# A change to a kernel

A Trainium2 kernel in Tile. Each change is traced through the code before it is run; then its result is given, and at the end why.

## The inputs

From the reference program:

~~~python
D_MODEL = 1024
BATCH = 1
SEQ = 512
DEPTH = 1
MEM_LEN = 256
HG_HEADS = 4
HG_KEY_DIM = 128
HG_VAL_DIM = 128
HG_CHUNK = 64
HG_QK = HG_HEADS * HG_KEY_DIM
HG_V = HG_HEADS * HG_VAL_DIM
SB_HEADS = 8
SB_HEAD_DIM = 64
SB_W = SB_HEADS * SB_HEAD_DIM
SB_BLOCK = 128
XA_HEADS = 4
XA_HEAD_DIM = D_MODEL // XA_HEADS
XA_W = XA_HEADS * XA_HEAD_DIM
N_GROUPS = 4
EXPERTS_PER_GROUP = 4
N_EXPERTS = N_GROUPS * EXPERTS_PER_GROUP
TOP_K_INNER = 2
EXPERT_FF = 512
IN_SPLITS = (HG_QK, HG_QK, HG_V, HG_V, SB_W, SB_W, SB_W, D_MODEL, D_MODEL)
N_IN = HG_QK * 2 + HG_V * 2 + SB_W * 3 + D_MODEL * 2
LN_EPS = 1e-5
RMS_EPS = 1e-6
DN_ALPHA = (2 * DEPTH) ** 0.25
DN_BETA = (8 * DEPTH) ** -0.25
kernel_name = "hybrid_hgrn2_stickbreaking_hmoe_deepnorm"
_drawn_inputs = setup_inputs
def setup_inputs(seed: int = 0) -> dict:
    key = jax.random.key(seed)
    ks = jax.random.split(key, 32)
    f32 = jnp.float32
    def nrm(k, shape, scale):
        return jax.random.normal(k, shape, f32) * scale
    def gain(k, shape):
        return jnp.ones(shape, f32) + 0.02 * jax.random.normal(k, shape, f32)
    return {
        "x": nrm(ks[0], (BATCH, SEQ, D_MODEL), 1.0),
        "mem": nrm(ks[1], (BATCH, MEM_LEN, D_MODEL), 1.0),
        "ln_in_g": gain(ks[2], (D_MODEL,)),
        "ln_in_b": nrm(ks[3], (D_MODEL,), 0.02),
        "w_in": nrm(ks[4], (DEPTH, D_MODEL, N_IN), D_MODEL ** -0.5),
        "hg_lb_logits": nrm(ks[5], (DEPTH + 1, HG_QK), 0.1),
        "hg_norm_g": gain(ks[6], (DEPTH, HG_VAL_DIM)),
        "w_branch_a": nrm(ks[7], (DEPTH, HG_V, D_MODEL), HG_V ** -0.5 * DN_BETA),
        "w_branch_b": nrm(ks[8], (DEPTH, SB_W, D_MODEL), SB_W ** -0.5 * DN_BETA),
        "w_mix_out": nrm(ks[9], (DEPTH, D_MODEL, D_MODEL), D_MODEL ** -0.5 * DN_BETA),
        "ln1_g": gain(ks[10], (DEPTH, D_MODEL)),
        "ln1_b": nrm(ks[11], (DEPTH, D_MODEL), 0.02),
        "xa_wq": nrm(ks[12], (DEPTH, D_MODEL, XA_W), D_MODEL ** -0.5),
        "xa_wk": nrm(ks[13], (DEPTH, D_MODEL, XA_W), D_MODEL ** -0.5),
        "xa_wv": nrm(ks[14], (DEPTH, D_MODEL, XA_W), D_MODEL ** -0.5 * DN_BETA),
        "xa_wo": nrm(ks[15], (DEPTH, XA_W, D_MODEL), XA_W ** -0.5 * DN_BETA),
        "ln2_g": gain(ks[16], (DEPTH, D_MODEL)),
        "ln2_b": nrm(ks[17], (DEPTH, D_MODEL), 0.02),
        "router_wg": nrm(ks[18], (DEPTH, D_MODEL, N_GROUPS), D_MODEL ** -0.5),
        "router_bg": nrm(ks[19], (DEPTH, N_GROUPS), 0.01),
        "router_we": nrm(ks[20], (DEPTH, D_MODEL, N_EXPERTS), D_MODEL ** -0.5),
        "router_be": nrm(ks[21], (DEPTH, N_EXPERTS), 0.01),
        "moe_w1": nrm(ks[22], (DEPTH, N_EXPERTS, D_MODEL, EXPERT_FF), D_MODEL ** -0.5),
        "moe_w3": nrm(ks[23], (DEPTH, N_EXPERTS, D_MODEL, EXPERT_FF), D_MODEL ** -0.5),
        "moe_w2": nrm(ks[24], (DEPTH, N_EXPERTS, EXPERT_FF, D_MODEL), EXPERT_FF ** -0.5 * DN_BETA),
        "ln3_g": gain(ks[25], (DEPTH, D_MODEL)),
        "ln3_b": nrm(ks[26], (DEPTH, D_MODEL), 0.02),
    }
def setup_inputs(seed=0):
    import zlib
    import numpy as np
    out = dict(_drawn_inputs(seed))
    spreads = {}
    factors = {'hg_lb_logits': 4.735,
     'hg_norm_g': 27.669,
     'router_bg': 22.019,
     'router_be': 34.094,
     'ln3_g': 21.811,
     'ln3_b': 21.869}
    for name, (base, spread) in spreads.items():
        noise = np.random.default_rng([zlib.crc32(name.encode()), seed]).standard_normal(out[name].shape)
        drawn = base * np.exp(spread * noise) if base else spread * noise
        out[name] = __import__('jax').numpy.asarray(drawn.astype(out[name].dtype))
    for name, factor in factors.items():
        out[name] = (out[name] * factor).astype(out[name].dtype)
    return out
~~~

## The kernel

This version passes the check below. Parts that the changes do not touch are left out, as marked.

~~~python
from contextlib import ExitStack
import concourse.bass as bass
import concourse.tile as tile
from concourse import mybir
from concourse._compat import with_exitstack
F32 = mybir.dt.float32
F32R = mybir.dt.float32r
BF = mybir.dt.bfloat16
I8 = mybir.dt.int8
I32 = mybir.dt.int32
AF = mybir.ActivationFunctionType
ALU = mybir.AluOpType
AX = mybir.AxisListType
P = 128
T = 512
NT = 4
D = 1024
ALPHA = 2.0 ** 0.25
WARM = 14
class Weights:
    def __init__(self, nc, ahead):
        self.nc, self.ahead = nc, ahead
        self.other = ()
        self.src, self.raw_free, self.raw, self.parts = [], [], {}, {}
        self.out_free, self.own = [], {}
        self.loaded = self.split = 0
        self.limit = 1 << 30
    def add(self, ap):
        self.src.append(ap)
        return len(self.src) - 1
    def buffers(self, raw=(), out=()):
        self.raw_free += raw
        self.out_free += out
        self.load()
    def load(self):
        while self.raw_free and self.loaded < len(self.src):
            ap, buf = self.src[self.loaded], self.raw_free.pop(0)
# ... lines 38 to 40 left out
    def prepare(self, upto):
        while self.split <= min(upto, self.limit, len(self.src) - 1):
# ... lines 43 to 45 left out
            hi, lo = self.own[j] = self.out_free.pop(0)
            raw = self.raw.pop(j)
            self.nc.scalar.copy(hi, raw)
            eng = self.nc.gpsimd if j in self.other else self.nc.vector
            eng.tensor_tensor(lo, raw, hi.bitcast(F32), op=ALU.subtract)
            n = self.src[j].shape[-1]
            self.parts[j] = tuple(a.rearrange("p (k n) -> p k n", n=n) for a in (hi, lo))
            self.split += 1
            self.raw_free.append(raw)
# ... lines 55 to 58 left out
    def done(self, j):
        del self.parts[j]
        self.out_free.append(self.own.pop(j))
@with_exitstack
def tile_kernel(ctx, tc, x, mem, ln_in_g, ln_in_b, w_in, hg_lb_logits, hg_norm_g, w_branch_a, w_branch_b,
                w_mix_out, ln1_g, ln1_b, xa_wq, xa_wk, xa_wv, xa_wo, ln2_g, ln2_b,
                router_wg, router_bg, router_we, router_be, moe_w1, moe_w3, moe_w2, ln3_g, ln3_b, out):
    nc = tc.nc
    ctx.enter_context(tc.manual_schedule())
    pp = ctx.enter_context(tc.tile_pool(name="pp", bufs=1))
    ps = ctx.enter_context(tc.tile_pool(name="ps", bufs=4, space=bass.MemoryType.PSUM))
# ... lines 70 to 72 left out
    W = Weights(nc, 2)
    def block(w, c0, nk):
        return [W.add(w[2 * q * P:(2 * q + 2) * P, c0:c0 + 512].rearrange("(k p) n -> p k n", p=P))
# ... lines 76 to 84 left out
    q_v.append(block(xa_wv, 512, 8))
    q_wo = [block(xa_wo, c, 8) for c in (0, 512)]
    q_w1, q_w3, q_w2 = {}, {}, {}
    for e in range(17):
        if e < 16:
            q_w1[e], q_w3[e] = block(moe_w1[0, e], 0, 8), block(moe_w3[0, e], 0, 8)
        if e > 0:
            q_w2[e - 1] = [W.add(moe_w2[0, e - 1, k * P:(k + 1) * P].rearrange("(k p) n -> p k n", p=P))
                           for k in range(4)]
    def acc():
        return ps.tile([P, 512], F32, tag="acc", name=nc.get_next_instruction_name() + "_acc")
    def msp():
        return ps.tile([P, 512], F32, tag="ms", name=nc.get_next_instruction_name() + "_ms")
    def slot(i, shape, dt=F32, name=None):
        return pp.tile(shape, dt, tag=f"slot{i}", name=name)
    def work(name, shape, dt=F32, bufs=2):
        return pp.tile(shape, dt, tag=name, bufs=bufs, name=nc.get_next_instruction_name() + name)
    xres = pp.tile([P, NT, D], F32, name="xres")
    nc.sync.dma_start(xres[:, 0], x[0:P])
    def row_bcast(ap, n):
        return bass.AP(tensor=ap.tensor, offset=ap.offset, ap=[[0, P], [1, n]])
    gb_in = pp.tile([P, 2, D], F32, tag="gb", name="gb_in")
    for i, v in enumerate((ln_in_g, ln_in_b)):
        nc.sync.dma_start(gb_in[:, i], row_bcast(v, D))
    def load_gb(g, b):
        t = pp.tile([P, 2, D], F32, tag="gb", name=nc.get_next_instruction_name() + "gb")
        nc.gpsimd.dma_start(t[:, 0], row_bcast(g, D))
        nc.gpsimd.dma_start(t[:, 1], row_bcast(b, D))
        return t[:, 0], t[:, 1]
    raws = pp.tile([P, 4, 1024], F32, name="raws")
    outs = pp.tile([P, 4, 2, 1024], F32R, name="outs")
    W.buffers([raws[:, i] for i in range(2)], [(outs[:, i, 0], outs[:, i, 1]) for i in range(4)])
    nc.sync.dma_start(xres[:, 1], x[P:2 * P])
    W.buffers([raws[:, i] for i in (2, 3)])
    for t in (2, 3):
        nc.sync.dma_start(xres[:, t], x[t * P:(t + 1) * P])
    ident = pp.tile([P, P], F32, name="ident")
# ... lines 122 to 124 left out
    mhalf = pp.tile([P, 16], F32, name="mhalf")
# ... lines 126 to 130 left out
    def split(hi, lo, src):
        nc.scalar.copy(hi, src)
        nc.vector.tensor_tensor(lo, src, hi.bitcast(F32), op=ALU.subtract)
# ... lines 134 to 143 left out
    def begin(gen, wait=0):
        side.append([gen, wait])
# ... lines 146 to 150 left out
    def half_stats(xt, st, i):
        nc.vector.bn_stats(st[:, i], xt[:, i * 512:(i + 1) * 512])
    def ln_stats(xt, st=None):
        if st is None:
            st = work("bnst", [P, 2, 6])
            half_stats(xt, st, 0)
        half_stats(xt, st, 1)
        mv = work("bnmv", [P, 4], bufs=4)
        nc.vector.bn_aggr(mv[:, 0:2], st.rearrange("p a b -> p (a b)"))
# ... lines 160 to 167 left out
    def transposed(xt, hi, lo, t, nk=8, reverse=False):
        for q in range(nk // 4):
            p = msp()
# ... lines 171 to 175 left out
            split(hi[q][:, :, t * P:(t + 1) * P], lo[q][:, :, t * P:(t + 1) * P], pv)
# ... lines 177 to 180 left out
    def natural(qs, xh, xl, evac, tiles=range(NT), before=None):
        accs = [acc() for t in tiles]
        for qi, j in enumerate(qs):
            if before:
                before(qi)
            w = W.get(j)
# ... lines 187 to 191 left out
            W.done(j)
    def natural_major(qss, xh, xl, evac, before=None):
        for t in range(NT):
            if before:
                before(t)
            for c, qs in enumerate(qss):
                a = acc()
                for qi, j in enumerate(qs):
                    piece(a, qi, len(qs), W.get(j), lambda k: xh(k, t), lambda k: xl(k, t))
                    if t == NT - 1:
                        W.done(j)
# ... lines 203 to 205 left out
    def trans(qs, xh, xl, evac, n=T):
        accs = [acc() for m in range(4)]
        for qi, j in enumerate(qs):
            wh, wl = W.get(j)
            for m, a in enumerate(accs):
# ... lines 211 to 217 left out
            W.done(j)
    def trans_major(qs, xh, xl, evac):
        ws = [W.get(j) for j in qs]
        for m in range(4):
            a = acc()
            for qi, (wh, wl) in enumerate(ws):
# ... lines 224 to 229 left out
        for j in qs:
            W.done(j)
    hTh = [slot(i, [P, 4, T], F32R, name=f"hTh{i}") for i in (0, 1)]
    hTl = [slot(i + 2, [P, 4, T], F32R, name=f"hTl{i}") for i in (0, 1)]
    def cols(ts):
        return lambda k, t: ts[k // 4][:, k % 4, t * P:(t + 1) * P]
    def rows(ts):
# ... lines 237 to 249 stand in the diff
        nc.gpsimd.tensor_scalar(sm[:, 5:6], sm[:, 3:4], sm[:, 4:5], 1.0 / D, op0=ALU.add, op1=ALU.mult)
        nc.gpsimd.tensor_scalar(sm[:, 6:7], sm[:, 5:6], 1e-5, None, op0=ALU.add)
        rsqrt(sm[:, 7:8], sm[:, 6:7])
    def act_normalise(xt, sm, gb):
        nc.vector.scalar_tensor_tensor(xt, xt, sm[:, 2:3], gb[0], op0=ALU.add, op1=ALU.mult)
        nc.vector.scalar_tensor_tensor(xt, xt, sm[:, 7:8], gb[1], op0=ALU.mult, op1=ALU.add)
    def entry():
        gb = gb_in[:, 0], gb_in[:, 1]
        W.prepare(q_i[0])
        transposed(xres[:, 0], hTh, hTl, 0)
        W.prepare(q_i[1])
        mv = ln_stats(xres[:, 1])
        W.prepare(q_i[3])
        normalise(xres[:, 1], mv, gb)
        sm = act_mean(xres[:, 2])
        yield 4
        transposed(xres[:, 1], hTh, hTl, 1, reverse=True)
        act_std(xres[:, 2], sm)
        act_normalise(xres[:, 2], sm, gb)
        sm = act_mean(xres[:, 3])
        act_std(xres[:, 3], sm)
        yield 3
        transposed(xres[:, 2], hTh, hTl, 2)
        act_normalise(xres[:, 3], sm, gb)
        yield 4
        transposed(xres[:, 3], hTh, hTl, 3, reverse=True)
    warm = msp()
    for i in range(WARM):
        nc.tensor.matmul(warm[:, 0:P], ident, ident, start=True, stop=True)
    layer_norm(xres[:, 0], (gb_in[:, 0], gb_in[:, 1]))
    lbl = pp.tile([P, 2, 4], F32, name="lbl")
    for r in range(2):
        nc.gpsimd.dma_start(lbl[:, r], hg_lb_logits[r].rearrange("(h p) -> p h", p=P))
    normg = pp.tile([P, P], F32, name="normg")
    nc.gpsimd.dma_start(normg, row_bcast(hg_norm_g, P))
# ... lines 285 to 287 left out
    masks = pp.tile([P, 2, 7, 64], I8, name="masks")
# ... lines 289 to 298 left out
    lb = pp.tile([P, 8], F32, name="lb")
    lbm = pp.tile([P, 4], F32, name="lbm")
# ... lines 301 to 306 left out
    nc.vector.tensor_scalar(lb[:, 4:8], lb[:, 0:4], -1.0, 1.0, op0=ALU.mult, op1=ALU.add)
    FF = slot(5, [P, 4, T], name="hgF")
    K = slot(7, [P, 4, T], name="hgK")
# ... lines 310 to 323 stand in the diff
    tots = slot(6, [P, 2048], name="hgtot")
    tot = {1: FF.rearrange("p h t -> p (h t)")}
    o_ = 0
    for lv in range(1, 8):
        n = 2048 >> lv
# ... lines 329 to 334 stand in the diff
        for h in range(4):
            p = msp()
            for c in range(4):
                s = slice(c * P, (c + 1) * P)
# ... lines 339 to 344 left out
        def strided(x, offset, dims):
            x = x[:, 0:1]
            return bass.AP(tensor=x.tensor, offset=x.offset + offset, ap=[list(x.ap[0])] + dims)
# ... lines 348 to 354 stand in the diff
                    nc.scalar.copy(keys[r].rearrange("p v (b u i) -> p v b u i", u=2, i=m)[:, :, :, w],
                                   kv[:, :, w, :, w])
            yield 2
            for r in range(2):
                p = msp()
                for hh in range(2):
                    for c in range(2):
                        qs = Q[:, 2 * r + hh, 2 * c * P:(2 * c + 2) * P]
                        nc.tensor.matmul(p[:, (2 * hh + c) * P:(2 * hh + c + 1) * P],
                                         keys[r][:, 2 * hh + c],
# ... lines 365 to 383 left out
        tc_ = pp.tile([P, 16], F32, name="tchunk")
# ... lines 385 to 389 left out
        for c in range(4):
            s = slice(c * P, (c + 1) * P)
            if c < 3:
# ... lines 393 to 399 stand in the diff
                hs = slice(h * P, (h + 1) * P)
                nc.tensor.matmul(o[:, hs], ST[:, h, c], V[:, c, hs], start=True, stop=c == 0)
                if c:
                    nc.tensor.matmul(o[:, hs], Q[:, h, s], S[:, hs], start=False, stop=True)
            yield 1
            if c < 3:
                dsp = msp()
# ... lines 407 to 413 stand in the diff
                        nc.vector.tensor_copy(S2[:, hs], dsp[:, hs])
                    else:
# ... lines 416 to 428 stand in the diff
            yield 4
            transposed(on, [oTa_h], [oTa_l], c, nk=4)
            yield 1
    begin(hgrn())
    QS = slot(11, [P, 4, T], name="sbQ")
# ... lines 434 to 440 stand in the diff
                                normg[:, None, :].to_broadcast([P, 4, P]), op=ALU.mult)
    natural(q_g, cols(hTh), cols(hTl), ev_g)
    trans(q_qs, rows(hTh), rows(hTl), lambda m, a: nc.scalar.copy(QS[:, m], a))
    trans(q_ks, rows(hTh), rows(hTl), lambda m, a: nc.scalar.copy(KS[:, m], a))
    natural(q_vs, cols(hTh), cols(hTl), lambda t, a: nc.scalar.copy(VS[:, t], a))
    Y = [pp.tile([P, 4, T], F32, tag="gb", name="ya0"), None]
    trans(q_ga[0], rows(hTh), rows(hTl), lambda m, a: nc.scalar.activation(Y[0][:, m], a, AF.Sigmoid))
# ... lines 448 to 451 left out
    sbk = pp.tile([P, 2, T + 1], F32, name="sbk")
    def stick():
        items = [(pr, e, b) for pr in range(4) for e in range(2) for b in range(4)]
        AT, wts, o = {}, {}, {}
        def weights(pr, e, b):
            es = slice(64 * e, 64 * e + 64)
            n = (b + 1) * P
# ... lines 459 to 467 stand in the diff
            nc.scalar.activation(kt[:, ev], zt[:, ev], AF.Sigmoid, scale=-0.125)
            if b > 0:
                nc.scalar.activation(kt[:, od], zt[:, od, ::-1], AF.Sigmoid, scale=-0.125)
# ... lines 471 to 474 left out
            nc.gpsimd.affine_select(be[:, d], be[:, d], pattern=[[2 * w - 1, P]], compare_op=ALU.is_gt, fill=0.0,
                                    base=0, channel_multiplier=1 - 2 * w)
            nc.vector.tensor_tensor_scan(rest[:, :n][:, ::-1], kp[:, n:0:-1], kp[:, n:0:-1], 1.0, ALU.mult,
# ... lines 478 to 481 left out
            wts[pr, e, b] = be
        def turn(pr, e, b):
            if b == 0:
                AT[pr, e] = slot((4, 7)[e], [P, 4, T], name=f"sbAT{pr}{e}")
            be = wts.pop((pr, e, b))
            n = (b + 1) * P
            tp = msp()
            for j in range(b + 1):
                nc.tensor.transpose(tp[:, j * P:(j + 1) * P], be[:, j * P:(j + 1) * P], ident)
            nc.scalar.copy(AT[pr, e][:, :b + 1, b * P:n], tp[:, :n].rearrange("p (j n) -> p j n", n=P))
        def values(pr, e):
            h = 2 * pr + e
            es = slice(64 * e, 64 * e + 64)
            if e == 0:
                o[pr] = msp()
# ... lines 497 to 512 left out
    trans(q_ga[1], rows(hTh), rows(hTl), lambda m, a: nc.scalar.activation(Y[1][:, m], a, AF.Sigmoid))
    for cb in range(2):
        trans(q_ba[cb], lambda k: oTa_h[:, k], lambda k: oTa_l[:, k],
              lambda m, a: nc.vector.tensor_tensor(Y[cb][:, m], Y[cb][:, m], a, op=ALU.mult))
    gt = [slot(5 + cb, [P, 4, T], name=f"gateb{cb}") for cb in range(2)]
# ... lines 518 to 523 stand in the diff
    nc.gpsimd.dma_start(memt, mem.rearrange("(t p) d -> p t d", p=P))
    def turned(o, i):
        o, i = (x.rearrange("p (c w n) -> p c w n", w=2, n=P) for x in (o, i))
        return (o[:, :, 0], i[:, :, 0]), (o[:, :, 1], i[:, :, 1, ::-1])
    for cb in range(2):
        def ev_b(m, a):
# ... lines 530 to 532 left out
            for (hi, x), (lo, _) in zip(turned(mTh[cb][:, m], g), turned(mTl[cb][:, m], g)):
                split(hi, lo, x)
        trans_major(q_bb[cb], lambda k: oTb_h[:, k], lambda k: oTb_l[:, k], ev_b)
    gb1 = load_gb(ln1_g, ln1_b)
    def residual(cb):
        def ev(t, a):
            s = xres[:, t, cb * 512:(cb + 1) * 512]
            nc.vector.scalar_tensor_tensor(s, s, ALPHA, a, op0=ALU.mult, op1=ALU.add)
# ... lines 541 to 551 left out
    def ev_mix1(c, t, a):
        residual(1)(t, a)
        layer_norm(xres[:, t], gb1)
# ... lines 555 to 559 left out
    def x1_side():
        yield 8
        for t in range(NT):
            transposed(xres[:, t], x1h, x1l, t)
# ... lines 564 to 576 left out
    def project_q(hp):
# ... lines 578 to 582 left out
        trans(q_xq[hp], rows(x1h), rows(x1l), ev_q)
    PT = {}
    xt, ex = {}, {}
    def scores(h, tp):
        s = msp()
        for u in range(2):
            t = 2 * tp + u
            for kk in range(2):
                mm3(s[:, u * 256:(u + 1) * 256], qT[h][:, 0, kk, t * P:(t + 1) * P],
                    qT[h][:, 1, kk, t * P:(t + 1) * P], KX[h // 2][:, 0, h % 2 * 2 + kk],
                    KX[h // 2][:, 1, h % 2 * 2 + kk], kk == 0, kk == 1)
# ... lines 594 to 600 stand in the diff
                                 accum_out=mx[:, 4 + u:5 + u])
        nc.vector.reciprocal(mx[:, 6:8], mx[:, 4:6])
        for u in range(2):
            us = slice(u * 256, (u + 1) * 256)
            nc.vector.tensor_scalar(x[:, us], x[:, us], mx[:, 6 + u:7 + u], None, op0=ALU.mult)
    def turn(h, tp):
        if tp == 0:
            xt[h] = [msp(), msp()]
        x = ex.pop((h, tp))
        for u in range(2):
            t = 2 * tp + u
            for mc in range(2):
                nc.tensor.transpose(xt[h][mc][:, t * P:(t + 1) * P], x[:, u * 256 + mc * P:u * 256 + (mc + 1) * P],
                                    ident)
# ... lines 615 to 622 stand in the diff
        o = msp()
        cs = slice(h % 2 * 256 + vc * P, h % 2 * 256 + (vc + 1) * P)
        for mc in range(2):
            mm3(o, VX[h // 2][:, 0, mc, cs], VX[h // 2][:, 1, mc, cs], *PT[h][mc], mc == 0, mc == 1)
# ... lines 627 to 633 left out
    def ring(tags):
        for i in tags:
            r = slot(i, [P, 2, D], name=f"ring{i}")
            rings[i] = [r[:, 0], r[:, 1]]
            W.buffers(rings[i])
    rings, attended = {}, []
    def cross_start():
        for h, part in ((0, scores), (0, turn), (1, scores)):
            for tp in range(2):
                part(h, tp)
                yield 2
    def cross_rest():
        for h, part in ((0, attend), (1, turn), (2, scores), (1, attend), (2, turn), (3, scores), (2, attend),
# ... lines 647 to 650 left out
            if part is attend:
                attended.append(h)
# ... lines 653 to 656 left out
    rw = pp.tile([P, 8, 20], F32, name="rw")
    nc.gpsimd.dma_start(rw[:, :, 0:4], router_wg[0].rearrange("(k p) n -> p k n", p=P))
    nc.gpsimd.dma_start(rw[:, :, 4:20], router_we[0].rearrange("(k p) n -> p k n", p=P))
    rbias = pp.tile([P, 20], F32, name="rbias")
    nc.gpsimd.dma_start(rbias[:, 0:4], row_bcast(router_bg, 4))
    nc.gpsimd.dma_start(rbias[:, 4:20], row_bcast(router_be, 16))
    gb_p = pp.tile([P, 2, 8], F32, name="gb_p")
    for i, v in enumerate((ln2_g, ln2_b)):
# ... lines 665 to 675 left out
    st2 = pp.tile([P, NT, 2, 6], F32, name="st2")
    def ev_wo0(t, a):
        residual(0)(t, a)
        half_stats(xres[:, t], st2[:, t], 0)
# ... lines 680 to 686 stand in the diff
        yield 2
        p = msp()
        for k in range(8):
            nc.tensor.matmul(p[:, 0:40], ones, wgb[:, k].rearrange("p a n -> p (a n)"), start=k == 0, stop=k == 7)
        nc.vector.tensor_scalar(rcon[:, 0], p[:, 0:20], -1.0, None, op0=ALU.mult)
        nc.vector.tensor_tensor(rcon[:, 1], p[:, 20:40], rbias, op=ALU.add)
    def before_wo(qi):
        while qi not in attended:
# ... lines 695 to 707 stand in the diff
        for d in shape:
            n *= d
        w = n if dt != BF else n // 2
# ... lines 711 to 719 left out
    slots_b = take([P], BF)
    nc.gpsimd.iota(slots_b, pattern=[[1, P]], base=1, channel_multiplier=0, allow_small_or_imprecise_dtypes=True)
    ones_b = take([P], BF)
    nc.gpsimd.memset(ones_b, 1.0)
    tri_b = take([P], BF)
# ... lines 725 to 731 left out
    x2T = {}
    x2d = tc.dram_tile([T, D], F32, name="x2d")
    NE = 16
    Mb = take([NT, NE], BF)
# ... lines 736 to 738 left out
    C = take([5, 2, NT, NE], BF)
    gates = take([3, 2, NT])
    logits = take([NT, 5, 4])
# ... lines 742 to 754 stand in the diff
            rtp[t] = msp()
        for k in range(4 * q, 4 * q + 4):
            nc.tensor.matmul(rtp[t][:, 0:20], x2T[t, q][:, k % 4], wgb[:, k, 0], start=k == 0, stop=k == 7)
    def route_x2(t, eng):
# ... lines 759 to 766 stand in the diff
        nc.vector.scalar_tensor_tensor(L, rcon[:, 0], mv[:, 0:1], rtp[t][:, 0:20], op0=ALU.mult, op1=ALU.add)
        nc.vector.scalar_tensor_tensor(L, L, mv[:, 3:4], rcon[:, 1], op0=ALU.mult, op1=ALU.add)
    def experts(x):
        return x.rearrange("p t (j k) -> p t j k", k=4)
# ... lines 771 to 777 stand in the diff
            if i < 3:
                nc.vector.tensor_tensor(A[:, :, :, i, i + 1:4], L[:, :, :, i + 1:4],
                                        L[:, :, :, i:i + 1].to_broadcast([P, n, 5, 3 - i]), op=ALU.is_gt)
        nc.vector.tensor_reduce(R.rearrange("p t j i -> p (t j i)"), A.rearrange("p t j i k -> p (t j i) k"),
# ... lines 782 to 787 left out
    def route_place(ts):
        p = msp()
# ... lines 790 to 811 left out
    def gather0(t, q):
        if t == 0:
            xg0.append(acc())
        for k in range(4):
            c = (4 * q + k) * P
            nc.tensor.matmul(xg0[q][:, k * P:(k + 1) * P], xres[:, t, c:c + P], oh0[:, t],
                             start=t == 0 and k == 0, stop=t == NT - 1 and k == 3)
    def sums(o, items):
        for i, (r, t, k) in enumerate(items):
# ... lines 821 to 861 left out
    gparts = take([3, 2 * NT], BF)
    all_rt = [(r, t) for t in range(NT) for r in range(2)]
    def gather(e):
        nc.gpsimd.indirect_dma_start(out=xy, out_offset=None, in_=x2d[:, :],
# ... lines 866 to 872 left out
    def route_second(t):
# ... lines 874 to 879 left out
        if t > 0:
            ts = slice(t // 2 * 2, t + 1)
# ... lines 882 to 893 left out
    def ev_wo(c, t, a):
        residual(1)(t, a)
        mvs[t] = ln_stats(xres[:, t], st2[:, t])
        if t == 1:
            extra = slot(t, [P, 2, D], F32R, name="extra")
            W.buffers((), [(extra[:, 0], extra[:, 1])])
        elif t < NT - 1:
            ring([t])
        if t == 2:
            W.limit = q_w1[0][1]
# ... lines 904 to 917 left out
    W.limit, W.ahead = len(W.src), 4
    W.prepare(q_w1[0][3])
# ... lines 920 to 923 left out
    xt, gb, mv = xres[:, t], gb2, mvs[t]
    nc.vector.scalar_tensor_tensor(xt, xt, mv[:, 0:1], gb[0], op0=ALU.subtract, op1=ALU.mult)
    route_logits(t)
    route_choose(slice(t, t + 1))
    nc.vector.scalar_tensor_tensor(xt, xt, mv[:, 3:4], gb[1], op0=ALU.mult, op1=ALU.add)
    nc.scalar.dma_start(x2d[t * P:(t + 1) * P], xt)
    route_place(slice(t, t + 1))
    gather0(3, 0)
    gather0(3, 1)
    W.limit, W.ahead = len(W.src), 4
    W.prepare(q_w1[0][1])
# ... lines 935 to 941 stand in the diff
    f1, c1 = fl.rearrange("p a b -> p (a b)"), cum.rearrange("p a b -> p (a b)")
    def count_tokens():
        p = counts[0] = msp()
        for t in range(NT):
            nc.tensor.matmul(p[:, 0:NE], ones_b, Mb[:, t], start=t == 0, stop=t == NT - 1)
    counts = [None]
    def count_blocks():
        nc.vector.tensor_tensor(fl, counts[0][:, 0:NE, None].to_broadcast([P, NE, 3]), bv, op=ALU.is_gt)
        nc.vector.tensor_reduce(cum[:, 0, 0:1], f1, op=ALU.add, axis=AX.X)
# ... lines 951 to 958 stand in the diff
        for i, v in enumerate((ev, bv)):
            nc.vector.tensor_tensor(w, hit, v.rearrange("p a b -> p (a b)")[:, None, :].to_broadcast([P, 8, 48]),
                                    op=ALU.mult)
# ... lines 962 to 968 left out
    def scatter(y, idx):
        nc.gpsimd.indirect_dma_start(out=yd[:, :], out_offset=bass.IndirectOffsetOnAxis(ap=idx, axis=0),
                                     in_=y, in_offset=None, compute_op=ALU.add)
    def one_block():
        nc.vector.tensor_copy(more[:, 0:1], listed[:, 0, 0:1])
        e = nc.sync.value_load(more[0:1, 0:1], min_val=0, max_val=NE - 1)
# ... lines 975 to 981 stand in the diff
        nc.vector.tensor_reduce(po[:, 0:4], t3[:, 0], op=ALU.add, axis=AX.XY)
        nc.vector.tensor_scalar(po[:, 0:4], po[:, 0:4], listed[:, 1, 0:1], None, op0=ALU.subtract)
        cb = work("oh2", [P, NT, 5], BF, bufs=1)
        for i, n in ((0, 2), (2, 3)):
            for k in range(n):
                nc.vector.tensor_tensor(t3[:, k].rearrange("p t r e -> p r t e"), C[:, i + k],
                                        eq[:, None, None, :].to_broadcast([P, 2, NT, NE]), op=ALU.mult)
# ... lines 989 to 995 stand in the diff
        for t in range(NT):
            nc.tensor.matmul(p[:, 0:5], oh[:, t], cb[:, t], start=t == 0, stop=t == NT - 1)
        ix = work("obx", [P, 2], I32, bufs=1)
        nc.vector.tensor_reduce(po[:, 8:9], p[:, 0:2], op=ALU.add, axis=AX.X)
        nc.vector.tensor_scalar(ix[:, 0:1], po[:, 8:9], 4096.0, None, op0=ALU.add)
        nc.vector.tensor_reduce(po[:, 4:5], p[:, 2:5], op=ALU.add, axis=AX.X)
        out_rows(ix[:, 1:2], po[:, 8:9], po[:, 9:10])
        nc.gpsimd.memset(xo, 0.0)
        nc.gpsimd.indirect_dma_start(out=xo, out_offset=None, in_=x2d[:, :],
                                     in_offset=bass.IndirectOffsetOnAxis(ap=ix[:, 0:1], axis=0),
                                     bounds_check=T - 1, oob_is_err=False)
        for q in range(2):
            p = acc()
            for i in range(4):
                nc.tensor.transpose(p[:, i * P:(i + 1) * P], xo[:, (4 * q + i) * P:(4 * q + i + 1) * P], ident)
            nc.scalar.copy(xoT[:, q * 512:(q + 1) * 512], p)
# ... lines 1012 to 1021 left out
        for w in (moe_w1, moe_w3):
            a = acc()
            for q in range(4):
                b = fetch(dyn(w, 2 * q * P, (2 * q + 2) * P))
                for kk in range(2):
                    k = 2 * q + kk
# ... lines 1028 to 1040 stand in the diff
            b = fetch(dyn(moe_w2, k * P, (k + 1) * P))
# ... lines 1042 to 1049 stand in the diff
    told = msp()
    route_base(t)
    route_told(slice(2, 4))
    def tell():
# ... lines 1054 to 1067 left out
    gbr = pp.tile([P, 2, D], F32, tag="gb", name="ringgb")
    scratch = [gbr[:, 0], gbr[:, 1], xres[:, 2], xres[:, 3]]
    def turn_in(e):
        t, xg = xgT, xy
        for q in range(2):
            p = msp()
# ... lines 1074 to 1077 left out
    hT = {}
    def up(e, qs):
        a = acc()
        for qi, j in enumerate(qs):
            piece(a, qi, 4, W.get(j), lambda k: xgT[:, 0, k], lambda k: xgT[:, 1, k])
            W.done(j)
            tick()
# ... lines 1085 to 1091 stand in the diff
        if e == 0:
            finish()
            nc.scalar.activation(sl, a, AF.Silu)
        nc.vector.tensor_tensor(sl, sl, b, op=ALU.mult)
        return sl
    def turn_hidden(e, h):
# ... lines 1098 to 1104 stand in the diff
        hh, hl = hT.pop(e)
        for k, j in enumerate(q_w2[e]):
            wh, wl = W.get(j)
            for n in range(2):
                ns = slice(n * 512, (n + 1) * 512)
                mm3(a[n], hh[:, k * P:(k + 1) * P], hl[:, k * P:(k + 1) * P], wh[:, 0, ns], wl[:, 0, ns], k == 0,
                    k == 3)
            W.done(j)
            tick()
        if last:
            return a
        ys = gbr[:, 0]
        for n in range(2):
            nc.scalar.activation(ys[:, n * 512:(n + 1) * 512], a[n], AF.Copy, scale=gate[:, e:e + 1])
        scatter(ys, sidx[:, e:e + 1])
    for e in range(NE):
        if e == NE - 1:
            W.ahead = 2
        h = hidden(e)
        if e == 0:
            more_blocks()
            W.buffers(scratch[1:])
            begin(tell_gates())
        if e + 1 < NE:
            turn_in(e + 1)
        if e + 2 < NE:
            gather(e + 2)
        if 0 < e < NE - 1:
# ... lines 1133 to 1143 stand in the diff
    free = [b for b in W.raw_free if not any(b is h for h in rings[2])]
    gs, zs = free[0:2], free[2:6]
    for i, v in enumerate((ln3_g, ln3_b)):
        nc.sync.dma_start(gs[i], row_bcast(v, D))
    for t in range(NT):
        nc.sync.dma_start(zs[t], yd[t * P:(t + 1) * P])
    yh, yl = {}, {}
    def gated(e, a):
        b = slot(3 if e < NE - 1 else 2, [P, 2, 2, T], F32R, name=f"yg{e}")
        yh[e], yl[e] = b[:, 0], b[:, 1]
        for n in range(2):
            nc.scalar.activation(yh[e][:, n], a[n], AF.Copy, scale=gate[:, e:e + 1])
            nc.vector.scalar_tensor_tensor(yl[e][:, n], a[n], gate[:, e:e + 1], yh[e][:, n].bitcast(F32),
                                           op0=ALU.mult, op1=ALU.subtract)
    def combine(e, t, o, start, stop):
        for n in range(2):
            nc.tensor.matmul(o[n], own[e][:, t * P:(t + 1) * P], yh[e][:, n], start=start, stop=False)
            nc.tensor.matmul(o[n], own[e][:, t * P:(t + 1) * P], yl[e][:, n], start=False, stop=stop)
    a = down(NE - 2, True)
    turn_hidden(NE - 1, h)
    gated(NE - 2, a)
    a = down(NE - 1, True)
    os = [[msp(), msp()], [msp(), msp()], [acc(), acc()]]
    for t in range(3):
        combine(NE - 2, t, os[t], True, False)
    gated(NE - 1, a)
    os.append([acc(), acc()])
    st = pp.tile([P, NT, 8], F32, name="st3")
    sq = free.pop()
    ys = [free.pop() for t in range(NT)]
    def send(t):
        nc.sync.dma_start(out[t * P:(t + 1) * P], ys[t])
    for t in range(NT):
        if t == NT - 1:
            combine(NE - 2, t, os[t], True, False)
        combine(NE - 1, t, os[t], False, True)
        z, s, y = zs[t], st[:, t], ys[t]
        for n in range(2):
            zn = z[:, n * T:(n + 1) * T]
            nc.vector.scalar_tensor_tensor(zn, os[t][n], 1.0, zn, op0=ALU.mult, op1=ALU.add, accum_out=s[:, n:n + 1])
        nc.vector.tensor_scalar(s[:, 2:3], s[:, 0:1], s[:, 1:2], -1.0 / D, op0=ALU.add, op1=ALU.mult)
        nc.scalar.activation(sq, z, AF.Square, bias=s[:, 2:3], accum_out=s[:, 3:4])
        nc.gpsimd.tensor_scalar(s[:, 4:5], s[:, 3:4], 1.0 / D, 1e-5, op0=ALU.mult, op1=ALU.add)
        rsqrt(s[:, 5:6], s[:, 4:5])
        nc.vector.scalar_tensor_tensor(y, z, s[:, 2:3], gs[0], op0=ALU.add, op1=ALU.mult)
        if t:
            nc.scalar.mul(ys[t - 1], ys[t - 1], st[:, t - 1, 5:6])
            nc.gpsimd.tensor_tensor(ys[t - 1], ys[t - 1], gs[1], op=ALU.add)
            send(t - 1)
    nc.vector.scalar_tensor_tensor(y, y, s[:, 5:6], gs[1], op0=ALU.mult, op1=ALU.add)
    send(NT - 1)
_INS = ['x', 'mem', 'ln_in_g', 'ln_in_b', 'w_in', 'hg_lb_logits', 'hg_norm_g', 'w_branch_a', 'w_branch_b',
        'w_mix_out', 'ln1_g', 'ln1_b', 'xa_wq', 'xa_wk', 'xa_wv', 'xa_wo', 'ln2_g', 'ln2_b', 'router_wg',
        'router_bg', 'router_we', 'router_be', 'moe_w1', 'moe_w3', 'moe_w2', 'ln3_g', 'ln3_b']
_OUTS = [((1, 512, 1024), 'float32')]
def kernel(**inputs):
    import numpy as _np
# ... lines 1201 to 1206 left out
    for name in _INS:
        a = _np.ascontiguousarray(inputs[name])
        arrays[f"in_{name}_dram"] = a
        args.append(nc.dram_tensor(f"in_{name}_dram", a.shape, _mybir.dt.from_np(a.dtype), kind="ExternalInput").ap())
    for i, (shape, dtype) in enumerate(_OUTS):
        dt = _mybir.dt.from_np(_np.dtype(dtype))
        args.append(nc.dram_tensor(f"out_{i}_dram", shape, dt, kind="ExternalOutput").ap())
# ... lines 1214 to 1218 left out
~~~

## The check

Each version is built for the chip and then run in the instruction-level simulator with its race detector on. The run must end, and the outputs must be finite and agree with the reference within bounds. A version can fail by a data race, a semaphore race, a deadlock, NaN or inf, wrong values, a read of memory that it has not written, or a refusal by the build. The simulator fills memory that was never written with NaN and refuses most reads of bytes that still belong to an earlier tile. Tile gives a tile its slot at its first write; tiles of one tag take their slots in the order in which the code first writes them, while other ready work may be reordered; a deadlock over slots is found when the kernel is built.

## Change 1, to the kernel above

~~~diff
--- before.py
+++ after.py
@@ -237,13 +237,13 @@
         return lambda k: ts[k // 4][:, k % 4]
     V = slot(4, [P, NT, 512], name="hgV")
     def act_mean(xt):
-        junk, sm = work("w2k", [P, 512], bufs=7), work("bnmv8", [P, 8])
+        junk, sm = work("w2k", [P, 512], bufs=5), work("bnmv8", [P, 8])
         for i in range(2):
             nc.scalar.activation(junk, xt[:, i * 512:(i + 1) * 512], AF.Copy, accum_out=sm[:, i:i + 1])
         nc.vector.tensor_scalar(sm[:, 2:3], sm[:, 0:1], sm[:, 1:2], -1.0 / D, op0=ALU.add, op1=ALU.mult)
         return sm
     def act_std(xt, sm):
-        junk = work("w2k", [P, 512], bufs=7)
+        junk = work("w2k", [P, 512], bufs=5)
         for i in range(2):
             nc.scalar.activation(junk, xt[:, i * 512:(i + 1) * 512], AF.Square, bias=sm[:, 2:3],
                                  accum_out=sm[:, 3 + i:4 + i])
@@ -310,14 +310,14 @@
     Q = slot(8, [P, 4, T], name="hgQ")
     ST = slot(9, [P, 4, 4, P], name="hgST")
     def ev_f(h, a):
-        sg = work("w2k", [P, T], bufs=7)
+        sg = work("w2k", [P, T], bufs=5)
         nc.scalar.activation(sg, a, AF.Sigmoid)
         nc.vector.tensor_scalar(FF[:, h], sg, lb[:, 4 + h:5 + h], lb[:, h:h + 1], op0=ALU.mult, op1=ALU.add)
         nc.vector.tensor_scalar(K[:, h], FF[:, h], -1.0, 1.0, op0=ALU.mult, op1=ALU.add)
     trans(q_f, rows(hTh), rows(hTl), ev_f)
     trans(q_q, rows(hTh), rows(hTl), lambda h, a: nc.scalar.copy(Q[:, h], a))
     yd = tc.dram_tile([T + P, D], F32, name="yd")
-    zero = work("w2k", [P, T], bufs=7)
+    zero = work("w2k", [P, T], bufs=5)
     nc.gpsimd.memset(zero, 0.0)
     for n in range(2):
         nc.gpsimd.dma_start(yd[T:, n * T:(n + 1) * T], zero)
@@ -329,6 +329,7 @@
         tot[1 << lv] = tots[:, o_:o_ + n]
         o_ += n
     G = slot(10, [P, NT, 512], name="hgG")
+    wx = pp.tile([P, 2, T], F32, name="wx")
     oTa_h = oTa_l = None
     def hgrn():
         nonlocal oTa_h, oTa_l
@@ -348,7 +349,7 @@
         for lv in range(7):
             m = 1 << lv
             nb = 64 // m
-            keys = [work("w2k", [P, 4, P], bufs=7) for r in range(2)]
+            keys = [wx[:, r].rearrange("p (v n) -> p v n", n=P) for r in range(2)]
             for r in range(2):
                 kv = K[:, 2 * r:2 * r + 2].rearrange("p h (c w b u i) -> p (h c) w b u i", c=2, w=2, u=2, i=m)
                 for w in range(2):
@@ -393,7 +394,7 @@
                 kn = msp()
                 for h in range(4):
                     nc.tensor.transpose(kn[:, h * P:(h + 1) * P], K[:, h, s], ident)
-                ks = work("w2k", [P, 512], bufs=7)
+                ks = work("w2k", [P, 512], bufs=5)
                 nc.scalar.copy(ks, kn)
             o = msp()
             for h in range(4):
@@ -407,7 +408,7 @@
                 for h in range(4):
                     hs = slice(h * P, (h + 1) * P)
                     nc.tensor.matmul(dsp[:, hs], ks[:, hs], V[:, c, hs], start=True, stop=True)
-                S2 = work("w2k", [P, 512], bufs=7)
+                S2 = work("w2k", [P, 512], bufs=5)
                 for h in range(4):
                     hs = slice(h * P, (h + 1) * P)
                     if c == 0:
@@ -416,13 +417,13 @@
                         nc.vector.scalar_tensor_tensor(S2[:, hs], S[:, hs], tcv[:, h, c:c + 1], dsp[:, hs],
                                                        op0=ALU.mult, op1=ALU.add)
                 S = S2
-            sq = work("w2k", [P, 512], bufs=7)
+            sq = work("w2k", [P, 512], bufs=5)
             nc.scalar.activation(sq, o, AF.Square)
             ss = work("hgss", [P, 12])
             nc.vector.tensor_reduce(ss[:, 0:4], sq.rearrange("p (h v) -> p h v", v=P), op=ALU.add, axis=AX.X)
             nc.vector.tensor_scalar(ss[:, 4:8], ss[:, 0:4], 1.0 / P, 1e-6, op0=ALU.mult, op1=ALU.add)
             rsqrt(ss[:, 8:12], ss[:, 4:8])
-            on = work("w2k", [P, 512], bufs=7)
+            on = work("w2k", [P, 512], bufs=5)
             nc.vector.tensor_tensor(on.rearrange("p (h v) -> p h v", v=P), o.rearrange("p (h v) -> p h v", v=P),
                                     ss[:, 8:12, None].to_broadcast([P, 4, P]), op=ALU.mult)
             nc.vector.tensor_tensor(on, on, G[:, c], op=ALU.mult)
@@ -434,7 +435,7 @@
     KS = slot(12, [P, 4, T], name="sbK")
     VS = slot(13, [P, NT, 512], name="sbV")
     def ev_g(t, a):
-        sg = work("w2k", [P, T], bufs=7)
+        sg = work("w2k", [P, T], bufs=5)
         nc.scalar.activation(sg, a, AF.Sigmoid)
         nc.vector.tensor_tensor(sg, a, sg, op=ALU.mult)
         nc.vector.tensor_tensor(G[:, t].rearrange("p (h v) -> p h v", v=P), sg.rearrange("p (h v) -> p h v", v=P),
@@ -459,9 +460,9 @@
             d = slice(b * P, n)
             z = msp()
             nc.tensor.matmul(z[:, :n], QS[es, pr, d], KS[es, pr, 0:n], start=True, stop=True)
-            be = work("w2k", [P, T], bufs=7)
+            be = work("w2k", [P, T], bufs=5)
             kp = sbk[:, b % 2]
-            rest = work("w2k", [P, T], bufs=7)
+            rest = wx[:, b % 2]
             nc.scalar.activation(be[:, :n], z[:, :n], AF.Sigmoid, scale=0.125)
             kt, zt, bt, rt = (x.rearrange("p (c n) -> p c n", n=P) for x in (kp[:, :T], z, be, rest))
             ev, od = slice(0, b + 1, 2), slice(1, b + 1, 2)
@@ -518,6 +519,7 @@
     for cb in range(2):
         trans(q_gb[cb], rows(hTh), rows(hTl), lambda m, a: nc.scalar.activation(gt[cb][:, m], a, AF.Sigmoid))
     finish()
+    W.buffers([sbk.rearrange("p a n -> p (a n)")[:, 0:D]])
     mTh = [slot(i, [P, 4, T], F32R, name=f"mTh{i}") for i in (4, 11)]
     mTl = [slot(i, [P, 4, T], F32R, name=f"mTl{i}") for i in (7, 12)]
     memt = slot(0, [P, 2, D], name="memt")
@@ -594,7 +596,7 @@
         mx = work("xamx", [P, 8], bufs=4)
         nc.vector.tensor_reduce(mx[:, 0:2], s.rearrange("p (u m) -> p u m", u=2), op=ALU.max, axis=AX.X)
         nc.vector.tensor_scalar(mx[:, 2:4], mx[:, 0:2], -1.0 / 16, None, op0=ALU.mult)
-        x = ex[h, tp] = work("w2k", [P, 512], bufs=7)
+        x = ex[h, tp] = wx[:, tp]
         for u in range(2):
             us = slice(u * 256, (u + 1) * 256)
             nc.scalar.activation(x[:, us], s[:, us], AF.Exp, bias=mx[:, 2 + u:3 + u], scale=1.0 / 16,
@@ -615,8 +617,8 @@
         if tp == 1:
             PT[h] = []
             for mc in range(2):
-                hi = work("w2k", [P, T], F32R, bufs=7)
-                lo = work("w2k", [P, T], F32R, bufs=7)
+                hi = work("w2k", [P, T], F32R, bufs=5)
+                lo = work("w2k", [P, T], F32R, bufs=5)
                 split(hi, lo, xt[h][mc])
                 PT[h].append((hi, lo))
     def attend(h, vc):
@@ -680,7 +682,7 @@
     wgb = pp.tile([P, 8, 2, 20], F32, name="wgb")
     rcon = pp.tile([P, 2, 20], F32, name="rcon")
     def route_consts():
-        ones = work("w2k", [P, P], bufs=7)
+        ones = work("w2k", [P, P], bufs=5)
         nc.gpsimd.memset(ones, 1.0)
         for i in range(2):
             nc.vector.tensor_tensor(wgb[:, :, i], rw, gb_p[:, i, :, None].to_broadcast([P, 8, 20]), op=ALU.mult)
@@ -695,13 +697,14 @@
             tick()
         if qi == 3:
             finish()
+            W.buffers([wx.rearrange("p a n -> p (a n)")])
             begin(route_consts())
     W.limit = q_wo[1][-1]
     W.other = q_w1[0] + q_w3[0][1::2]
     natural(q_wo[0], oc(0), oc(1), ev_wo0, before=before_wo)
     s8 = slot(8, [P, 2, D], name="s8")
     room = [s8[:, 0], rw.rearrange("p k n -> p (k n)"),
-            sbk.rearrange("p a n -> p (a n)")]
+            s8[:, 1]]
     used = [0, 0, 0]
     def take(shape, dt=F32, where=0):
         n = 1
@@ -742,13 +745,13 @@
     rank = take([NT, 5, 4], where=1)
     gexp = take([NT, 6], where=1)
     oh_b = [take([NT, P], BF, where=2) for r in range(2)]
-    xy = s8[:, 1]
+    xy = xres[:, 0]
     rtp = {}
     def route_in(t, q):
         p = msp()
         for i in range(4):
             nc.tensor.transpose(p[:, i * P:(i + 1) * P], xres[:, t, (4 * q + i) * P:(4 * q + i + 1) * P], ident)
-        x2T[t, q] = work("w2k", [P, 4, P], bufs=7)
+        x2T[t, q] = work("w2k", [P, 4, P], bufs=5)
         nc.scalar.copy(x2T[t, q].rearrange("p k n -> p (k n)"), p)
     def route_scores(t, q):
         if q == 0:
@@ -759,8 +762,11 @@
         normalise(xres[:, t], mvs[t], gb2)
         eng.dma_start(x2d[t * P:(t + 1) * P], xres[:, t])
     def route_base(t):
-        nc.scalar.mul(xy, xres[:, t], ALPHA)
-        nc.gpsimd.dma_start(yd[t * P:(t + 1) * P], xy)
+        for n in range(2):
+            ns = slice(n * T, (n + 1) * T)
+            z = work("w2k", [P, T], bufs=5)
+            nc.scalar.mul(z, xres[:, t, ns], ALPHA)
+            nc.gpsimd.dma_start(yd[t * P:(t + 1) * P, ns], z)
     def route_logits(t):
         mv = mvs[t]
         L = logits[:, t].rearrange("p j k -> p (j k)")
@@ -771,7 +777,7 @@
     def route_choose(ts):
         L, R = logits[:, ts], rank[:, ts]
         n = L.shape[1]
-        A = work("w2k", [P, n, 5, 4, 4], bufs=7)
+        A = work("w2k", [P, n, 5, 4, 4], bufs=5)
         for i in range(4):
             nc.vector.tensor_tensor(A[:, :, :, i, 0:i + 1], L[:, :, :, 0:i + 1],
                                     L[:, :, :, i:i + 1].to_broadcast([P, n, 5, i + 1]), op=ALU.is_ge)
@@ -935,7 +941,7 @@
     xgT = slot(3, [P, 2, 8, P], F32R, name="xgT")
     for q in range(2):
         split(xgT[:, 0, 4 * q:4 * q + 4], xgT[:, 1, 4 * q:4 * q + 4], xg0[q].rearrange("p (k n) -> p k n", n=P))
-    W.buffers([xres[:, u] for u in range(2)])
+    W.buffers([xres[:, 1]])
     ev, bv, fl, cum = (blk[:, i] for i in range(4))
     nc.gpsimd.iota(ev, pattern=[[1, NE], [0, 3]], base=0, channel_multiplier=0, allow_small_or_imprecise_dtypes=True)
     nc.gpsimd.iota(bv, pattern=[[0, NE], [P, 3]], base=P, channel_multiplier=0, allow_small_or_imprecise_dtypes=True)
@@ -951,8 +957,8 @@
         nc.vector.tensor_copy(more[:, 8:9], cum[:, 0, 0:1])
     def list_blocks():
         nc.vector.tensor_tensor_scan(c1, f1, f1, 0.0, ALU.add, ALU.bypass)
-        w = work("w2k", [P, 8, 48], bufs=7)
-        hit = work("w2k", [P, 8, 48], bufs=7)
+        w = work("w2k", [P, 8, 48], bufs=5)
+        hit = work("w2k", [P, 8, 48], bufs=5)
         nc.vector.tensor_tensor(hit, c1[:, None, :].to_broadcast([P, 8, 48]),
                                 nth[:, :, None].to_broadcast([P, 8, 48]), op=ALU.is_equal)
         nc.vector.tensor_tensor(hit, hit, f1[:, None, :].to_broadcast([P, 8, 48]), op=ALU.mult)
@@ -975,7 +981,7 @@
         eq = pp.tile([P, NE], F32, name="ob_eq", tag="rtL", bufs=2)
         nc.vector.tensor_scalar(eq, iota16, listed[:, 0, 0:1], None, op0=ALU.is_equal)
         xo, xoT, *g2 = scratch
-        t3 = work("w2k", [P, 3, NT, 2, NE], bufs=7)
+        t3 = work("w2k", [P, 3, NT, 2, NE], bufs=5)
         po = work("ob64", [P, 64], bufs=1)
         nc.vector.tensor_tensor(t3[:, 0].rearrange("p t r e -> p r t e"), pm,
                                 eq[:, None, None, :].to_broadcast([P, 2, NT, NE]), op=ALU.mult)
@@ -989,7 +995,7 @@
             for k in range(n):
                 nc.vector.tensor_reduce(po[:, 16:20], t3[:, k], op=ALU.add, axis=AX.XY)
                 nc.vector.tensor_copy(cb[:, :, i + k], po[:, 16:20])
-        oh = work("w2k", [P, NT, P], BF, bufs=7)
+        oh = work("w2k", [P, NT, P], BF, bufs=5)
         for t in range(NT):
             nc.vector.tensor_scalar(oh[:, t], slots_b, po[:, t:t + 1], None, op0=ALU.is_equal)
         p = msp()
@@ -1028,13 +1034,12 @@
                     nc.tensor.matmul(a, xoT[:, k * P:(k + 1) * P], b[:, kk * 512:(kk + 1) * 512], start=k == 0,
                                      stop=k == 7)
             hs.append(a)
-        h = work("w2k", [P, T], bufs=7)
+        h, ht = xo[:, 0:T], xo[:, T:]
         nc.scalar.activation(h, hs[0], AF.Silu)
         nc.vector.tensor_tensor(h, h, hs[1], op=ALU.mult)
         p = msp()
         for i in range(4):
             nc.tensor.transpose(p[:, i * P:(i + 1) * P], h[:, i * P:(i + 1) * P], ident)
-        ht = work("w2k", [P, T], bufs=7)
         nc.scalar.copy(ht, p)
         a = [acc(), acc()]
         for k in range(4):
@@ -1042,8 +1047,8 @@
             for j in range(2):
                 nc.tensor.matmul(a[j], ht[:, k * P:(k + 1) * P], b[:, j * 512:(j + 1) * 512], start=k == 0, stop=k == 3)
         for j in range(2):
-            nc.scalar.activation(xo[:, j * 512:(j + 1) * 512], a[j], AF.Copy, scale=po[:, 4:5])
-        scatter(xo, ix[:, 1:2])
+            nc.scalar.activation(xoT[:, j * 512:(j + 1) * 512], a[j], AF.Copy, scale=po[:, 4:5])
+        scatter(xoT, ix[:, 1:2])
         nx = work("ob64", [P, 64], bufs=1)
         nc.vector.tensor_copy(nx[:, 0:14].rearrange("p (a b) -> p a b", a=2), listed[:, :, 1:8])
         nc.vector.tensor_copy(listed[:, :, 0:7], nx[:, 0:14].rearrange("p (a b) -> p a b", a=2))
@@ -1085,7 +1090,7 @@
         return a
     def hidden(e):
         a = up(e, q_w1[e])
-        sl = work("w2k", [P, T], bufs=7)
+        sl = work("w2k", [P, T], bufs=5)
         if e > 0:
             nc.scalar.activation(sl, a, AF.Silu)
         b = up(e, q_w3[e])
@@ -1098,7 +1103,7 @@
         p = msp()
         for i in range(4):
             nc.tensor.transpose(p[:, i * P:(i + 1) * P], h[:, i * P:(i + 1) * P], ident)
-        hT[e] = (work("w2k", [P, T], F32R, bufs=7), work("w2k", [P, T], F32R, bufs=7))
+        hT[e] = (work("w2k", [P, T], F32R, bufs=5), work("w2k", [P, T], F32R, bufs=5))
         split(*hT[e], p)
     def down(e, last=False):
         a = [acc(), acc()]
@@ -1133,11 +1138,11 @@
             down(e - 1)
         if e < NE - 1:
             turn_hidden(e, h)
-    iota_t = work("w2k", [P, T], bufs=7)
+    iota_t = work("w2k", [P, T], bufs=5)
     nc.gpsimd.iota(iota_t, pattern=[[1, T]], base=-4096, channel_multiplier=0, allow_small_or_imprecise_dtypes=True)
     own = {}
     def owners(e):
-        own[e] = work("w2k", [P, T], F32R, bufs=7)
+        own[e] = work("w2k", [P, T], F32R, bufs=5)
         nc.vector.tensor_scalar(own[e], iota_t, tok[:, e:e + 1], None, op0=ALU.is_equal)
     owners(NE - 2)
     owners(NE - 1)
~~~

### Trace

1. Hunks in order.
- act_mean, act_std, ev_f, `zero`: tag "w2k" goes from bufs=7 to 5.
- New `wx` [P, 2, T] F32 in pool pp.
- hgrn: `keys` become `wx[:, r]`; ks, S2, sq, on stay w2k with 5. ev_g: 5.
- stick: `be` w2k with 5; `rest` becomes `wx[:, b % 2]`.
- After `finish()`, `W.buffers` receives sbk's first 1024 columns.
- scores: x becomes `wx[:, tp]`; PT's hi and lo are w2k with 5.
- before_wo gives all of wx to `W.buffers`. `room[2]` becomes `s8[:, 1]`, and `xy` becomes `xres[:, 0]`.
- route_base goes through two w2k halves; x2T and A with 5. `W.buffers` loses `xres[:, 0]`.
- list_blocks, one_block: w, hit, t3, oh with 5; h and ht live in xo; the result goes to xoT.
- hidden, turn_hidden, iota_t, own: w2k with 5.

2. Space. The largest w2k tile here is 2048 bytes: [P, 512] F32. t3 is 3·4·2·16·4 = 1536 bytes, A at n = 4 is 1280, w is 1536. Two slots return 4096 bytes and wx takes 2·512·4 = 4096. Growth is zero.

3. wx in hgrn. Does level lv+1 overwrite keys that are still needed? The copies fill `keys[r]` for w = 0 and 1, a `yield 2` follows, and the matmuls read `keys[r][:, 2 * hh + c]` before the next level's copies are traced. Tile's access history orders that reuse. The view has the shape of the old tile. Could stick write wx during the yield? tick's body and the line that begins stick are left out. turn puts AT in slots 4 and 7, which hold hgV and hgK, so stick plainly follows hgrn's use of those. No printed line interleaves the two.

4. wx in stick. `tensor_tensor_scan(rest[:, :n][:, ::-1], ...)` writes it at width n, and its view `rt` has the same [P, 4, 128] shape as `bt`. `rest` is local to weights and only `be` goes to `wts`. The consuming lines 478 to 481 are left out, but nothing carries `rest` further.

5. wx in cross-attention. Is `wx[:, tp]` overwritten before turn reads it? The order is scores(0), turn(0), scores(1) in cross_start; cross_rest runs attend(0), turn(1), scores(2), attend(1), turn(2), scores(3). Each scores(h+1) is traced after turn(h) has taken both halves. PT[h] needs four w2k tiles, and attend(h-1) precedes turn(h), so four of five slots suffice.

6. Lending to the weight stream. sbk is lent after the `finish()` that ends stick, and `[:, 0:D]` of its 1026 columns is contiguous. wx is lent after the `finish()` in before_wo at qi == 3, with cross-attention drained. `room[2]` must no longer be sbk, and `s8[:, 1]` is free because xy moved. oh_b takes 2·4·128·2 = 2048 of its 4096 bytes.

7. xy as `xres[:, 0]`. Who still needs tile 0 of x2? gather0(0) and route_base(0) do; gather of later experts reads x2d, which is complete only after t = 3. The removal from `W.buffers` keeps weight loads off that half. Skipped gather rows would show finite activations rather than NaN, since the row was written by normalise. The traced point of the first gather is partly left out.

8. one_block. `h` overwrites xo after the eight transposes have read xo into xoT. `ht` takes the other half, whose copy also follows those reads. xoT is overwritten by the scaled result only after both matmul groups that read it. scatter then reads xoT. The values hold.

9. The pool at 5, hgrn: at the top of a chunk S, ks and S2 are live, then sq and on with S2, plus one ev_g sg. That is within 5, given slots taken from a free pool.

10. The pool at 5, experts. For a middle e = 5: hT[4] holds 2, sl of hidden(5) holds 1; down(4) pops hT[4], then turn_hidden(5) takes 2. The peak is 3, and it returns to 2 when sl has been read. At e = 0, sl plus w, hit, t3 and oh makes at most 5.

11. The pool at 5, the tail. At e = 14, down(13) runs and turn_hidden(14) makes hT[14] (2 tiles). At e = 15, hidden(15) makes sl (1). `if 0 < e < NE - 1` skips down(14), and `if e < NE - 1` skips turn_hidden(15). Three are live on leaving the loop. Then `iota_t` makes 4, `owners(NE - 2)` makes 5, and `owners(NE - 1)` asks for a sixth.

12. Can any of the five be released before own[15] is written? hT[14] is last read by `a = down(NE - 2, True)`, which is later. sl is last read by `turn_hidden(NE - 1, h)`, later still. iota_t is read by the very instruction that writes own[15]. own[14] is read by combine, after down(15). None can be released ahead in code order. With 7 slots the same count of 6 fitted.

13. Could the matmuls of down(14) run ahead on TensorE and free hT[14]? They need all four pieces of q_w2[14]. `W.ahead = 2` is set at e = 15. The pieces follow q_w3[15] in src, so the last get in hidden(15) appears to prepare only pieces 0 and 1, though get's body is left out. Pieces 2 and 3 are split by `eng.tensor_tensor(lo, raw, ...)` on VectorE, since `other` names only expert 0's weights. That instruction is traced after `nc.vector.tensor_scalar(own[e], ...)`. The Trainium skill's PSUM page states that the VectorE queue is strict FIFO. So, with the written order kept on VectorE, own[15] waits for hT[14], hT[14] for down(14)'s last matmul, that for piece 2 or 3, and that for the VectorE queue behind own[15]. The cycle closes in code order.

14. Could the scheduler lift down(14) above own[15]? If ready work is reordered freely, down(14) takes no w2k tile and could go first. The kernel enters `tc.manual_schedule()`, whose name points to the written order being kept; its body is not printed. This is an escape.

15. The lent buffers behind the final free list: xres[:, 0] leaves, sbk and wx join, so their total grows by one. All entries are [P, 1024]. Its count does not fall.

16. Weighing. The wx lifetimes, the xy move and one_block close on the printed lines. The tail needs six w2k tiles at once from five slots, and with the written order kept no release can come first. The forecast is a slot deadlock found at the build, at own[15]; a pass remains possible if down(14) is moved ahead of it.

Verdict before the run: it deadlocks (chance of passing: 22 in 100).

### Result

The version deadlocked.

~~~text
DeadlockException: Deadlock detected!
Tile I-7763w2k_7764 (needed by I-7765, InstTensorScalarPtr from kernel.py::1146) is waiting for a slot of tag 'w2k' of pool 'pp' (bufs=5); all of that tag's slots are held by I-7683w2k_7684, I-7685w2k_7686, I-7719w2k_7720, I-7757w2k_7758, I-7760w2k_7761.
If the tiles on a line above must be live at the same time, raise bufs= for their tag or give some of them another tag.
  line 1219, in kernel: with _tile.TileContext(nc) as tc:
~~~

## Trying a fix

Steps 11 to 13 found it. I-7763 is own[15], requested at line 1146; likely I-7683 and I-7685 are hT[14], I-7719 sl, I-7757 iota_t, I-7760 own[14]. One tile can leave w2k; `gbr[:, 0]` is idle after down(13).

~~~diff
--- before.py
+++ after.py
@@ -1139,5 +1139,5 @@
         if e < NE - 1:
             turn_hidden(e, h)
-    iota_t = work("w2k", [P, T], bufs=5)
+    iota_t = gbr[:, 0, 0:T]
     nc.gpsimd.iota(iota_t, pattern=[[1, T]], base=-4096, channel_multiplier=0, allow_small_or_imprecise_dtypes=True)
     own = {}
~~~

hT[14], sl, own[14] and own[15] fill exactly five slots; after down(14) the pair of hT[15] takes the places of hT[14]. Only `scratch[1:]` is lent, so no weight or final load lands in `gbr[:, 0]`, and the iota waits for the scatter of down(13). No space is added. The risk left is a fault that the build's stop hid, in the xy move, one_block or the lent buffers. Chance of passing: 84 in 100.

The patched version passed the check.

The patch cures the fault for the check: the run, in the simulator and not on a chip, shows that the tail now fits five slots. All of change 1 stays except the "w2k" place of `iota_t`, and it adds one ordering: the iota now waits for the scatter of down(13) to read `gbr[:, 0]`.

## Why change 1 failed

The deciding rule, which comes from the message, is that a tile waits until a slot of its tag is released; the code after the loop takes tiles before the lines that would release the earlier ones. The same lines stand in the passing kernel, where `bufs=7` held six tiles, so own[15] did not have to wait for any of the other five.

On a chip. The build stops while the instructions are being ordered, so no program exists and nothing reaches a chip.

The trace in hindsight. Step 11 decided it, and step 12 holds: no release comes first in the order of the code. Step 13 rested on the left-out body of `get`, as it said, and the message does not show whether its VectorE cycle took part. Step 14 guessed from the name `manual_schedule`; the result shows that `down(14)` was not lifted ahead, but not whether the written order or the cycle of step 13 held it back. Steps 3 and 4 also leaned on left-out lines of `stick`; the patched version keeps those uses of `wx` and passes. The other hunks passed only together with the patch, so no run tested any of them alone.

To carry over. When a tag's `bufs` is cut, count its live tiles at every place that takes one, loop exits included: a skipped last-trip consumer, here `down(14)`, leaves tiles held while the code after the loop takes more.
